# A change to a kernel

A Trainium2 kernel in raw Bass. Each change is traced through the code before it is run; then its result is given, and at the end why.

## The inputs

From the reference program:

~~~python
D_MODEL = 2048
BATCH = 1
SEQ = 256
DEPTH = 2
N_A = DEPTH // 2
N_B = DEPTH - N_A
A_QK_DIM = 128
A_V_DIM = 2 * A_QK_DIM
A_HEADS = D_MODEL // A_V_DIM
A_WIDTH = A_HEADS * A_V_DIM
B_HEAD_DIM = 128
B_HEADS = D_MODEL // B_HEAD_DIM
B_WIDTH = B_HEADS * B_HEAD_DIM
BLOCK = 128
NEG = -1e30
EPS = 1e-5
DN_ALPHA = (2.0 * DEPTH) ** 0.25
DN_BETA = (8.0 * DEPTH) ** -0.25
DEPTH_2 = 1
GRID_W = 64
CTX_LEN = 256
N_MIXERS = 2
S5_GROUP = 16
S5_GROUPS = D_MODEL // S5_GROUP
S5_STATE = 64
S5_DT_MIN = 0.001
S5_DT_MAX = 0.1
HG_HEADS = 16
HG_DK = D_MODEL // HG_HEADS
HG_DV = D_MODEL // HG_HEADS
HG_CHUNK = 32
MLP_HIDDEN = 4 * D_MODEL
NORM_EPS = 1e-6
_drawn_inputs = setup_inputs
def setup_inputs(seed=0):
    out = dict(first_inputs(seed))
    for name, value in second_inputs(seed + 1).items():
        if name != "x":
            out[name + "_2"] = value
    return out
def setup_inputs(seed=0):
    import zlib
    import numpy as np
    out = dict(_drawn_inputs(seed))
    spreads = {}
    factors = {'b_mod': 5.731,
     'a_lam_q1': 7.892,
     'a_lam_k1': 8.0,
     'a_lam_q2': 8.0,
     'a_lam_k2': 6.597,
     'a_subln_g': 25.873,
     'kv_b_mod': 8.0,
     'ctx_2': 83.456,
     'c_ctx_2': 158.848,
     'norm_mix_pre_2': 3.799,
     'norm_mix_post_2': 4.011,
     'norm_mlp_pre_2': 3.584,
     'norm_mlp_post_2': 4.133,
     's5_a_re_2': 200.0,
     's5_a_im_2': 3.732,
     's5_log_dt_2': 4.764,
     's5_b_re_2': 4.348,
     's5_b_im_2': 4.294,
     's5_c_re_2': 4.315,
     's5_c_im_2': 4.269}
    for name, (base, spread) in spreads.items():
        noise = np.random.default_rng([zlib.crc32(name.encode()), seed]).standard_normal(out[name].shape)
        drawn = base * np.exp(spread * noise) if base else spread * noise
        out[name] = __import__('jax').numpy.asarray(drawn.astype(out[name].dtype))
    for name, factor in factors.items():
        out[name] = (out[name] * factor).astype(out[name].dtype)
    return out
~~~

## The kernel

This version passes the check below. Parts that the changes do not touch are left out, as marked.

~~~python
import math
from contextlib import ExitStack
import concourse.bass as bass
from concourse import mybir
F32 = mybir.dt.float32
F32R = mybir.dt.float32r
ALU = mybir.AluOpType
ACT = mybir.ActivationFunctionType
AX = mybir.AxisListType.X
MUL, ADD, SUB, MAX, MIN = ALU.mult, ALU.add, ALU.subtract, ALU.max, ALU.min
D = 2048
KT = 16
# ... lines 13 to 21 left out
class Turns:
    def __init__(self):
        self.at, self.turn, self.had = {}, {}, {}
    def use(self, key, group, dmas=1):
        k = self.turn.get(group, 0)
        self.turn[group] = k + 1
# ... lines 28 to 32 left out
        self.sems, self.n, self.own = sems, {}, None
    def up(self, name):
        self.n[name] = self.n.get(name, 0) + 1
        self.own = (self.sems[name], self.n[name])
        return self.sems[name], 1
# ... lines 38 to 41 left out
MOD_END = {g: max(j for j, (h, _) in enumerate(MODS) if h == g) for g, _ in MODS}
MOD_FIRST = {g: min(j for j, (h, _) in enumerate(MODS) if h == g) for g, _ in MODS}
MOD_GROUPS = sorted(MOD_END, key=MOD_END.get)
MOD_OFF = {"m2": 0, "m2x": 96, "m0": 128, "kv": 176, "m1": 208}
MOD_OF = {"m0s": "m0", "m0g": "m0", "m2a": "m2", "m2b": "m2", "m2c": "m2", "m1s": "m1", "m1g": "m1", "kv": "kv"}
# ... lines 47 to 52 left out
N_PRE, NT, NG = 12, 5, 4
TILES_FIRST, TILES_B, TILE_M2A = 24, 36, 166
U_TILES = 8
G_TILES = {1 + 10 * p + s: (16 * (N_PRE + 1 + p) + 2 * s, 16 * (N_PRE + 1 + p) + 2 * s + 2) for p in range(3) for s in range(8)}
GATE_OUT = {9 + 10 * p: N_PRE + 1 + p for p in range(3)}
# ... lines 58 to 64 left out
def tiles_by(part):
    return TILES_B + -(-(16 * N_PRE - TILES_B) * part // 96)
KK_AFTER = [min(16 * N_PRE, tiles_by(6 * (ch + 1)) + 2) for ch in range(16)]
def mod_done(group):
    return MOD_GROUPS.index(group) + 1
def tables():
    ring, bank = Turns(), Turns()
# ... lines 72 to 82 left out
    def tile(i):
        pn, k = divmod(i, 16)
        if k == 0:
            for b in range(2):
                bank.use(("proj", pn, b), GD if pn < N_PRE else GL)
        if k % 4 == 0:
            ring.use(("proj", pn, k // 4), slots)
# ... lines 90 to 97 left out
    for i in range(16 * N_PRE):
# ... lines 99 to 108 left out
    bank.use(("fu",), GC)
    for i in range(U_TILES):
        tile(16 * N_PRE + i)
    bank.use(("ss", 0), GC)
    for pc in range(8):
        tile(16 * N_PRE + U_TILES + pc)
        bank.use(("u", 0, pc), GC)
# ... lines 116 to 165 left out
    for pc in range(8):
        bank.use(("u", 1, pc), GC)
# ... lines 168 to 184 left out
            for q in range(4):
                bank.use(("bc", "mlp" if n == NS - 3 else "mix", q), GC)
        if n == N_MLP - 1:
            for k in range(8):
                bank.use(("xt", "mlp", k), GA)
    return ring, bank
def build(nc, A, out):
    ctx = ExitStack()
    with ctx:
        ring_t, bank_t = tables()
        names = ["rows", "x", "ctx", "hc", "kk", "lam", "sub", "b", "c", "ar", "ai", "dt", "ms0", "ms1", "cl0", "cl1", "toep", "out", "bcg", "bcb",
# ... lines 196 to 202 stand in the diff
        S = {n: ctx.enter_context(nc.semaphore(n)) for n in names}
        LANDED = [ctx.enter_context(nc.semaphore(f"ring{i}_landed")) for i in range(NSLOT)]
        FILLED = [ctx.enter_context(nc.semaphore(f"bank{i}_filled")) for i in range(7)]
        EMPTIED = [ctx.enter_context(nc.semaphore(f"bank{i}_emptied")) for i in range(7)]
        def landed(*key):
            i, n = ring_t.at[key]
            return LANDED[i], 16 * n
        def filled(*key):
            i, n = bank_t.at[key]
            return FILLED[i], n
        def emptied(*key):
# ... lines 214 to 217 left out
        def bank(*key):
            return banks[bank_t.at[key][0]]
        sb = lambda name, n: ctx.enter_context(nc.sbuf_tensor(name, [128, n], F32))
        sbr = lambda name, n: ctx.enter_context(nc.sbuf_tensor(name, [128, n], F32R))
# ... lines 222 to 230 left out
        st = sb("st", 256)
        cpad = sb("cpad", 512)
        ROWS = sb("mod_rows", 512)
        first = ctx.enter_context(ExitStack())
# ... lines 235 to 239 left out
        BBD = sb1("BBD", 512)
# ... lines 241 to 254 left out
        banks = [ctx.enter_context(nc.psum_tensor(f"bank{i}", [128, 512], F32)) for i in range(8)]
# ... lines 256 to 307 left out
        def M(name, a, n=16):
            return MODC[:, MOD_OFF[name] + a:MOD_OFF[name] + a + n]
# ... lines 310 to 317 left out
        def mod_c(j):
            group = MODS[j][0]
            return slice(1, 3) if group == "m2a" else slice(1, 2) if MOD_OF[group] == "m2" else slice(0, 1)
# ... lines 321 to 340 left out
        bd = BBD[:, :].rearrange("p (d r m) -> p d r m", d=8, r=2)
        win = A["a_w_in"][0]
        GXB = [sm[:, 0:512], reg(R3 + 2560, 512)]
        def stage(pnl):
            i, before = pnl % 3, pnl // 3
            return sm[:, 512 + 512 * i:1024 + 512 * i], f"st{i}", before
        def proj_dst(pnl):
            which, loc = pnl // 8, pnl % 8
            if which < 2:
                return proj_d[which][:, 512 * loc:512 * loc + 512]
            return proj_d[which].rearrange("p (t n) -> p t n", t=2)[:, loc % 2, 512 * (loc // 2):512 * (loc // 2) + 512]
        distm = L1[:, 0:512].rearrange("p (t s) -> p t s", t=2)
        negm = L1[:, 512:1024].rearrange("p (t s) -> p t s", t=2)
# ... lines 354 to 360 stand in the diff
        vmats = [y.rearrange("p (d r m) -> p d r m", d=4, r=2) for y in vrows]
        bls = [(reg(R3, 512), reg(R3 + 512, 512)), (reg(R3 + 1024, 512), reg(R3 + 1536, 512))]
        bt = reg(R3 + 2048, 512)
        stA, stB = SF[:, 0:256], SF[:, 256:512]
        t_1, t_2 = sm[:, 512:768], sm[:, 768:1024]
        def half2(y):
            return y.rearrange("p (r d) -> p r d", r=2)
        xv = tok2(0)
        UL = LT[:, 0:4096].rearrange("p (g c) -> p g c", c=32)
# ... lines 370 to 376 stand in the diff
        to_chunk = sm[:, 1168:1424].rearrange("p (s a t c) -> p s a t c", s=2, a=4, t=2)
        of_row = sm[:, 1696:1704]
        y_mlp_rows = reg(4096, 2048)
        def row_of(run, q):
            return HC[:, q, :].rearrange("p (e g h) -> p e g h", e=2, h=16), HT[run][:, :, :, q, :]
        qT, kT = (kmaj(4096), kmaj(24576)), (kmaj(12288), kmaj(16384))
        vN, gN, oN = (tok2(8192), tok2(0)), (tok2(0), tok2(20480)), (tok2(24576), tok2(20480))
        h_raw = {"q": kmaj(24576), "k": kmaj(16384)}
        bcA, lnG, lnB = reg(24576, 2048), reg(26624, 2048), MSB[:, :]
        res_tmp = sm[:, 0:512]
        exb = [MSB[:, 0:512], MSB[:, 1024:1536]]
        wk = L2[:, 0:1536].rearrange("p (i x) -> p i x", i=3)
# ... lines 389 to 421 left out
        PW, PG = HL[:, 1152:1152 + 512 * NT], WHI[:, 0:512 * NG]
        yN = y_mlp[:, :].rearrange("p (t n) -> p t n", t=2)
        aN = N1[:, :].rearrange("p (t n) -> p t n", t=2)
        SQ = sm[:, 0:1024]
# ... lines 426 to 442 left out
        def tile_hi(i):
            at, n = (PW, NT) if i < 16 * N_PRE else (PG, NG)
# ... lines 445 to 456 left out
        part_no = {key: i + 1 for i, key in enumerate(part_of)}
# ... lines 458 to 470 left out
        def sync_program(sp):
# ... lines 472 to 489 left out
            def tile(i):
                if i % 4 == 0:
                    load(("proj", i // 16), win, 0, 512 * (i // 16), i % 16 // 4)
# ... lines 493 to 496 left out
            for pn in range(N_PRE):
# ... lines 498 to 500 left out
            load_w(("proj", N_PRE), win, 0, 512 * N_PRE)
# ... lines 502 to 511 left out
            sp.wait_ge(S["blm"], 32)
# ... lines 513 to 577 left out
        def gpsimd_program(g):
# ... lines 579 to 601 left out
            for r_, nm in enumerate(("re", "im")):
                by_pair(reg(R1 + 2048 * r_, 2048), A[f"s5_b_{nm}_2"][0].rearrange("d g p h -> d g (p h)"), "b")
            for r_, nm in enumerate(("re", "im")):
# ... lines 605 to 608 left out
            for i, n in enumerate(("a_lam_q1", "a_lam_k1", "a_lam_q2", "a_lam_k2")):
                g.dma_start(lamv[:, 128 * i:128 * i + 128], A[n].to_broadcast([128, 128])).then_inc(S["lam"], 16)
            sent = 1
            for ch in range(16):
# ... lines 613 to 615 left out
                for g2 in range(2):
                    for r_ in range(2):
                        g.tensor_copy(bd[64 * g2:64 * g2 + 64, :, r_, 16 * g2:16 * g2 + 16],
                                      Bb[64 * g2:64 * g2 + 64, r_, d0:d0 + 8, :]
                                      ).then_inc(*o.up("bd" if g2 and r_ else "pool"))
# ... lines 621 to 623 left out
                while sent < N_PRE and 16 * sent + 20 < tiles_by(6 * ch + 6):
# ... lines 625 to 627 left out
                g.wait_ge(S["clm"], ch + 1)
                g.dma_start(dst[:, :, 0, :], clrv[:, :, oo:oo + 128]).then_inc(S[f"cl{ch % 2}"], 16)
                g.dma_start(dst[:, :, 1, :], cliv[:, :, oo:oo + 128]).then_inc(S[f"cl{ch % 2}"], 16)
                if ch == 15:
                    rows = A["ctx_2"][0].rearrange("(c q) (a n) -> a c q n", q=8, a=4)
                    for a_ in range(4):
                        g.dma_start(HC[32 * a_:32 * a_ + 32], rows[a_]).then_inc(S["ctx"], 16)
            for pn in range(sent, N_PRE):
# ... lines 636 to 639 left out
            def masks():
                g.wait_ge(*filled("proj", 15, 1))
                for t2 in range(2):
# ... lines 643 to 653 left out
                    g.affine_select(out=tri[:, t2, :], in_=tri[:, t2, :], compare_op=ALU.is_ge, fill=0.0,
                                    base=-128 * t2, pattern=[[1, 256]], channel_multiplier=-1).then_inc(*o.up("mask"))
            for b in range(32):
                if b in (0, *GATE_OUT):
                    pn = GATE_OUT.get(b, N_PRE)
# ... lines 659 to 683 left out
            for t2 in range(2):
                g.wait_ge(S["ln"], 3 + t2)
                for a_ in range(4):
                    p0 = 32 * a_ + 16 * t2
                    g.dma_start(HC[p0:p0 + 16], xv[:, t2, 512 * a_:512 * a_ + 512]).then_inc(S["hc"], 16)
# ... lines 689 to 691 left out
        def scalar_program(a):
# ... lines 693 to 695 left out
            def copy(dst, src, *to):
                return a.copy(dst, src).then_inc(*(to or o.up("act")))
# ... lines 698 to 700 left out
            def own():
                a.wait_ge(*o.own)
            def rsqrt(dst, var, tmp, r):
                a.wait_ge(S["var"], r + 1)
                act(tmp, var, ACT.Ln)
                own()
                act(dst, tmp, ACT.Exp, *o.up("rs0"), scale=-0.5)
# ... lines 708 to 742 left out
            def finish(n):
# ... lines 744 to 746 left out
                if kind == "q":
                    for j, b in enumerate(bs_):
# ... lines 749 to 751 left out
                elif kind == "g":
                    for j, b in enumerate(bs_):
# ... lines 754 to 757 left out
                elif kind == "k":
                    for j, b in enumerate(bs_):
# ... lines 760 to 762 left out
                elif kind == "v":
                    if p == 0:
                        a.wait_ge(S["x_out"], 16)
                    for j, b in enumerate(bs_):
                        a.wait_ge(*filled("step", n, j))
                        copy(vN[1][:, j, cs], b, *empty("step", n, j))
                elif kind == "value":
                    for j, b in enumerate(bs_):
# ... lines 771 to 774 left out
                elif kind == "gate":
                    for j, b in enumerate(bs_):
# ... lines 777 to 780 left out
                elif kind == "out" and gr == 0:
                    for j, b in enumerate(bs_):
                        a.wait_ge(*filled("step", n, j))
                        copy(yN[:, j, cs], b, *empty("step", n, j))
                elif kind == "in":
                    i = 2 * (4 * gr + p)
                    for j, b in enumerate(bs_):
                        a.wait_ge(*filled("step", n, j))
                        if i:
                            a.wait_ge(S["hid"], i + j - 1)
                        act(SQ[:, 512 * j:512 * j + 512], b, ACT.Relu, *empty("step", n, j))
                    for j in range(2):
# ... lines 793 to 799 stand in the diff
            act(tc[:, 2:4], tc[:, 0:2], ACT.Exp, *o.up("dtexp"))
            def mod(j):
                a.wait_ge(*filled("mod", j))
                if j:
                    a.wait_ge(S["mod_sum"], j)
                copy(ROWS[:, :], bank("mod", j)[:, :], *empty("mod", j))
            for j in range(8):
                mod(j)
            def split_in(which, raw_, acol_, bcol_, n_scol, dst, first=8 * NS):
                for k2 in turned_in(which, raw_, acol_, bcol_, n_scol):
                    if k2 > 1:
                        a.wait_ge(*emptied("xt", which, k2 - 3))
# ... lines 812 to 818 left out
            split_in(0, x_raw, sc1, M("m0", 0), 1, PHk)
            def tile(i):
                if i % 4 == 0:
                    a.wait_ge(*landed("proj", i // 16, i % 16 // 4))
                if i == 16 * N_PRE:
                    a.wait_ge(S["clm"], 16)
                elif i >= 16 * N_PRE + NG:
                    a.wait_ge(*tile_done(i - NG))
                elif NT <= i < 16 * N_PRE:
                    a.wait_ge(*tile_done(i - NT))
                copy(tile_hi(i), tile_raw(i), *o.up("thi"))
# ... lines 830 to 834 left out
            def project(pnl):
# ... lines 836 to 840 left out
                if which == 3:
                    if pnl > 25:
                        a.wait_ge(*emptied("proj", (pnl - 2) // 2, pnl % 2))
                    act(GXB[pnl % 2], b[:, :], ACT.Sigmoid, *o.up("gsig"))
# ... lines 845 to 849 left out
                else:
                    copy(buf, b[:, :], *empty(*key))
            for i in range(16 * N_PRE + NT):
                if i < 16 * N_PRE:
                    tile(i)
                pn, k = divmod(i - NT, 16)
                if pn == 1 and k < 8:
                    state(2 * k)
                    state(2 * k + 1)
                if pn >= 0 and k == 15:
                    project(2 * pn)
                    project(2 * pn + 1)
# ... lines 862 to 868 stand in the diff
                a.wait_ge(S["rstd"], run + 1)
                for q in range(1, 8, 2):
                    src, dst = row_of(run, q)
                    for e in range(2):
                        act(dst[:, e], src[:, e], ACT.Copy, *o.up("turn_a" if e else "act"), scale=rsu[:, q:q + 1])
            for i in range(NG):
                tile(16 * N_PRE + i)
# ... lines 876 to 889 stand in the diff
            project(2 * N_PRE + 1)
            def v_out(key, dst, d0):
                n = dst.shape[-1]
                bv = bank(*key)[:, 0:64 * n].rearrange("p (d r c) -> p d r c", r=2, c=32)
                dv = dst if d0 < 64 else dst[:, ::-1]
                a.wait_ge(*filled(*key))
                for r_ in range(2):
                    copy(dv[:, :, r_, :].rearrange("p k d -> p d k"), bv[:, :, r_, :],
                         *(empty(*key) if r_ else o.up("act")))
            for b in range(33):
                if b in GATE_OUT:
                    project(2 * GATE_OUT[b])
                    project(2 * GATE_OUT[b] + 1)
                if 1 < b < 32:
                    a.wait_ge(S[f"ms{b % 2}"], 16 * (b // 2))
                    a.wait_ge(*filled("vc", b - 2))
                for r in range(2 if b < 32 else 0):
                    a.wait_ge(*filled("bl", b, r))
                    copy(vmats[b % 2][:, :, r, :], bank("bl", b, r)[:, :].rearrange("p (d m) -> p d m", d=4), *empty("bl", b, r))
                for i in range(*G_TILES.get(b + 1, (0, 0))):
                    tile(i)
                if b:
# ... lines 912 to 917 stand in the diff
                if 0 <= t - 4 < 16:
                    i = t - 4
                    h, t2 = i // 2, i % 2
                    b = bank("ao", i)
                    a.wait_ge(*filled("ao", i))
                    copy(oN[0][:, t2, 256 * h:256 * h + 256], b[:, 0:256])
                    own()
                    act(MSB[:, 1792:2048], b[:, 0:256], ACT.Square, *empty("ao", i),
                        accum_out=ssq_a[:, 2 * h + t2:2 * h + t2 + 1])
                if 0 <= t - 1 < 16:
                    i = t - 1
# ... lines 929 to 931 left out
                        act(p[:, c, :], p[:, c, :], ACT.Exp, *o.up("aexp" if c else "act"), bias=s_[:, c:c + 1],
                            accum_out=s_[:, 2 + c:3 + c])
            rsqrt(st[:, 192:208], ssq_a, st[:, 224:240], 1)
            for h in range(4):
                w_hi(h)
            to_T(0)
            bcast("m0g", bcA)
            for n in range(N_W1):
                if n == N_Q:
                    rsqrt(st[:, 6:8], st[:, 4:6], st[:, 8:10], 2)
                    for j in MOD_AT_LN[0]:
# ... lines 943 to 948 stand in the diff
                    act(tz, tz, ACT.Exp)
                    own()
                    act(tz, tz, ACT.Ln, *o.up("zl"), bias=1.0)
                round_of(n, n in (N_Q - 1, N_W1 - 1))
                if n in MOD_AT_STEP:
                    mod(MOD_AT_STEP[n])
            for t in range(35):
                if 0 <= t - 2 < 32:
                    i = t - 2
                    w_ = 128 * (i % 2 + 1)
                    a.wait_ge(*filled("ft", i))
# ... lines 960 to 978 left out
            for t2 in range(2):
                a.wait_ge(S["ln"], 3 + t2)
                act(y_mlp_rows, xv[:, t2, :], ACT.Square, *o.up("sq" if t2 else "act"), accum_out=ss_lat[:, t2:t2 + 1])
# ... lines 982 to 984 left out
            turn(1)
# ... lines 986 to 1037 left out
                    a.wait_ge(S["gx"], q + 1)
                    act(e_, e_, ACT.Sigmoid, *o.up("gs"), scale=2.0 * GELU_C)
                    a.wait_ge(S["gz"], q + 1)
                    in_hi(HHk, zT, q)
                if t < 4:
                    if t == 0:
                        a.wait_ge(*emptied("z", 6))
                    own()
                    act(reg(8192 + 1024 * t, 1024), reg(4096 + 1024 * t, 1024), ACT.Square, *o.up("gq"))
            for n in range(N_GLU, N_MLP):
                round_of(n)
                if n == N_GLU + 2:
# ... lines 1050 to 1055 stand in the diff
                a.wait_ge(S["xres"], t2 + 1)
                own()
                act(junk_mix, xv[:, t2, :], ACT.Square, *o.up("xsq"), accum_out=st[:, 2 + t2:3 + t2])
            rsqrt(st[:, 0:1], st[:, 2:3], st[:, 4:5], 6)
            rsqrt(st[:, 1:2], st[:, 3:4], st[:, 5:6], 7)
            a.wait_ge(S["xn"], 1)
            split_in("mlp", raw, pcol, M("m2", 48), 4, HHk)
            for n in range(N_MLP, NS):
                round_of(n)
                if n in MOD_AT_STEP:
                    mod(MOD_AT_STEP[n])
                if n == NS - 3:
# ... lines 1068 to 1073 left out
        def vector_program(v):
            o = Order(S)
            def tt(dst, x, y, op, *to):
                return v.tensor_tensor(dst, x, y, op).then_inc(*(to or o.up("dve")))
            def ts(dst, x, s1, s2, o1, o2, *to):
                if s2 is None:
                    return v.tensor_scalar(dst, x, s1, None, o1).then_inc(*(to or o.up("dve")))
                return v.tensor_scalar(dst, x, s1, s2, o1, o2).then_inc(*(to or o.up("dve")))
# ... lines 1082 to 1084 left out
            def copy(dst, src, *to):
                return v.tensor_copy(dst, src).then_inc(*(to or o.up("dve")))
# ... lines 1087 to 1091 left out
            def own():
                v.wait_ge(*o.own)
            def newton(dst, var, tmp, r, *to):
                v.wait_ge(S["rs0"], r + 1)
                tt(tmp, dst, dst, MUL)
                own()
                tt(tmp, tmp, var, MUL)
                own()
                ts(tmp, tmp, -0.5, 1.5, MUL, ADD)
                own()
                tt(dst, dst, tmp, MUL, *to)
            def turned_in(which, dst, acol_, bcol_):
                for k2 in range(0, 8, 2):
# ... lines 1105 to 1107 left out
                    for j in range(2):
                        k = 2 * k2 + j
                        ts(dst[:, k, :], bank("xt", which, k2)[:, 256 * j:256 * j + 256], acol_[:, k:k + 1], bcol_[:, k:k + 1],
# ... lines 1111 to 1144 left out
            def finish(n):
# ... lines 1146 to 1148 left out
                if kind in ("wout0", "wout1"):
                    for j, b in enumerate(bs_):
# ... lines 1151 to 1156 left out
                        v.bn_stats(bs[:, j, p, :], xv[:, j, cs]).then_inc(*o.up("dve"))
                elif kind == "g":
                    for j, b in enumerate(bs_):
# ... lines 1160 to 1166 left out
                elif kind == "out" and gr:
                    for j, b in enumerate(bs_):
# ... lines 1169 to 1173 left out
                elif kind == "in":
                    i = 2 * (4 * gr + p)
                    for j in range(2):
                        sq = SQ[:, 512 * j:512 * j + 512]
                        v.wait_ge(*emptied("step", n, j))
                        tt(sq, sq, sq, MUL, *o.up("relu2"))
# ... lines 1180 to 1198 left out
            def project(pnl):
# ... lines 1200 to 1204 left out
                v.wait_ge(S["gsig"], pnl - 23)
# ... lines 1206 to 1215 left out
            ts(ctmp, C("c", 0, 48), -80.0, None, MAX, None, *o.up("cin"))
            v.wait_ge(S["cexp"], 1)
            ts(ctmp, ctmp, 1.0, None, ADD, None)
# ... lines 1219 to 1227 left out
            def discretise():
# ... lines 1229 to 1232 left out
                for g in range(2):
                    h = slice(g * 64, g * 64 + 64)
                    ts(zr[:, h], are[:, h], tc[:, 2 + g:3 + g], sc0, MUL, MUL)
                    ts(zi[:, h], aim[:, h], tc[:, 2 + g:3 + g], sc0, MUL, MUL)
                own()
                ts(wr, zr, 1.0 / 6, 1.0, MUL, ADD)
                ts(wi, zi, 1.0 / 6, None, MUL, None)
                for n in (5, 4, 3, 2):
# ... lines 1241 to 1252 left out
                    ts(wr, ta, 1.0 / n, 1.0, MUL, ADD)
                    ts(wi, tb, 1.0 / n, None, MUL, None)
# ... lines 1255 to 1268 left out
                for _ in range(DOUBLINGS):
# ... lines 1270 to 1277 left out
                    ts(wi, wi, 2.0, None, MUL, None)
# ... lines 1279 to 1301 left out
                ts(lbr, wr, 1.0, None, ADD, None)
# ... lines 1303 to 1312 left out
                for tau in range(9):
                    for r_, cur in enumerate((curr, curi)):
# ... lines 1315 to 1321 left out
                    if tau == 8:
                        copy(LR8[:, 0:128], curr)
                        copy(LR8[:, 128:256], curr)
                        ts(LS8[:, 0:128], curi, -1.0, None, MUL, None)
# ... lines 1326 to 1340 left out
            for _ in discretise():
                pass
            mod_bias("m0s")
            own()
            ts(sc1, M("m0", 16), 1.0, None, ADD, None, *o.up("scol"))
            split_in(0, x_raw, sc1, M("m0", 0), PHk, PLk, "pre")
            split = {"n": 0}
            def tiles(n):
                for i in range(split["n"], n):
                    v.wait_ge(S["thi"], i + 1)
                    tt(tile_lo(i), tile_raw(i), tile_hi(i), SUB, *o.up("tlo"))
                    if i == TILE_M2A:
# ... lines 1353 to 1358 stand in the diff
                return x.unsqueeze(2).to_broadcast([128, 128, 16])
            tiles(TILES_FIRST)
            v.wait_ge(*emptied("st", "b", 7))
            own()
            tt(tmpb, bT[:, 1], bcw(tci), MUL)
            tiles(TILES_FIRST + 2)
            v.wait_ge(*filled("st", "c", 7))
            tt(Bb[:, 0], bT[:, 0], bcw(tcr), MUL)
            tiles(TILES_FIRST + 4)
            own()
            tt(Bb[:, 0], Bb[:, 0], tmpb, SUB)
            tiles(TILES_FIRST + 6)
            own()
            tt(tmpb, bT[:, 0], bcw(tci), MUL)
            tiles(TILES_FIRST + 8)
            tt(Bb[:, 1], bT[:, 1], bcw(tcr), MUL)
            tiles(TILES_FIRST + 10)
            own()
            tt(Bb[:, 1], Bb[:, 1], tmpb, ADD, *o.up("Bbar"))
            tiles(TILES_B)
            v.wait_ge(S["sub"], 16)
            ts(SUBG[:, :], SUBG[:, :], 1.0 - LAM_INIT, None, MUL, None)
# ... lines 1381 to 1422 left out
            for ch in range(16):
# ... lines 1424 to 1426 left out
                for part in cmul(cT[:, 0], cT[:, 1], L1v, 8, 9, 8 * ch, *cl_bufs[ch % 2], ct, True, "clm"):
                    tiles(tiles_by(6 * ch + part))
# ... lines 1429 to 1435 left out
            v.reduce_sum(ls[:, 1:2], lamv[:, 256:384], AX).then_inc(*o.up("lamx"))
            v.wait_ge(S["lame"], 1)
            tt(nlam, ls[:, 3:4], ls[:, 2:3], SUB)
            own()
            ts(nlam, nlam, -LAM_INIT, None, ADD, None)
# ... lines 1441 to 1443 left out
            def u_piece(run, pc):
                gs = slice(16 * pc, 16 * pc + 16)
                v.wait_ge(*filled("u", run, pc))
                y = u_of[run][:, gs, :]
                tt(y, bank("u", run, pc)[:, :].rearrange("p (g c) -> p g c", g=16), by_group(run, 0, gs), MUL, *empty("u", run, pc))
                own()
                tt(y, y, by_group(run, 1, gs), ADD, *o.up("u_made"))
            def u_norm(run):
                v.wait_ge(*filled("ss", run))
                copy(varu, bank("ss", run)[:, 0:8], *empty("ss", run))
                own()
                ts(varu, varu, 1.0 / D, 1e-6, MUL, ADD, *o.up("var"))
                newton(rsu, varu, tmpu, (0, 4)[run], *o.up("rstd"))
            def turn(run):
                v.wait_ge(S["rstd"], run + 1)
                for q in range(0, 8, 2):
                    src, dst = row_of(run, q)
# ... lines 1461 to 1479 stand in the diff
            def bl(b):
                if b > 1:
                    v.wait_ge(*filled("bl", b - 2, 1))
                for _ in cmul(Bb[:, 0], Bb[:, 1], L2v, 4, 8, 4 * b, *bls[b % 2], bt, False, "blm"):
                    pass
            bl(0)
            bl(1)
            tiles(G_TILES[1][1])
            for b in range(1, 32):
                if b in GATE_OUT:
                    project(2 * GATE_OUT[b])
# ... lines 1491 to 1493 left out
                if b + 1 in G_TILES:
                    tiles(G_TILES[b + 1][1])
# ... lines 1496 to 1516 left out
            v.wait_ge(S["mask"], 2)
            for t in range(20):
# ... lines 1519 to 1525 left out
                if 0 <= t - 2 < 16:
# ... lines 1527 to 1532 left out
                    ts(p[:, 0, :], p[:, 0, :], s_[:, 4:5], None, MUL, None)
# ... lines 1534 to 1550 left out
            ts(ssq_a, ssq_a, 1.0 / 256, 1e-5, MUL, ADD, *o.up("var"))
# ... lines 1552 to 1563 left out
            def layer_norm(l):
                mv = st[:, 0:4].rearrange("p (t s) -> p t s", t=2)
                own()
                for t2 in range(2):
                    v.bn_aggr(mv[:, t2, :], bs[:, t2, :, :].rearrange("p c s -> p (c s)")).then_inc(*o.up("dve"))
                own()
                ts(st[:, 4:6], mv[:, :, 1], 1e-5, None, ADD, None, *o.up("var"))
# ... lines 1571 to 1582 left out
            for n in range(N_W1):
                if n == N_Q:
# ... lines 1585 to 1587 left out
                    ts(sc1, M("m1", 16), 1.0, None, ADD, None, *o.up("scol"))
                    split_in("q", h_raw["q"], sc1, M("m1", 0), AHk, ALk, N_Q, 8 * n)
                    scan_ctx(2)
                elif n == N_K:
# ... lines 1592 to 1594 left out
                    ts(sc1, M("kv", 16), 1.0, None, ADD, None, *o.up("scol"))
                    split_in("k", h_raw["k"], sc1, M("kv", 0), AHk, ALk, N_K)
# ... lines 1597 to 1601 left out
                    ts(tz, zz, -1.0, None, MUL, None)
                    own()
                    tt(tz, tz, zz, MIN, *o.up("zt"))
                    ts(lf, zz, 0.0, None, MIN, None)
# ... lines 1606 to 1614 left out
            ts(nFT[0:16, :], bank("nFT")[0:16, 0:256], -1.0, None, MUL, None, *empty("nFT"))
# ... lines 1616 to 1655 left out
            v.wait_ge(S["sq"], 2)
            for t2 in range(2):
                ts(ss_rows[:, t2, :], of_row, ss_lat[:, t2:t2 + 1], None, MUL, None, *o.up("ss_rows"))
            u_norm(1)
            v.wait_ge(S["hc"], 16 * 8)
            turn(1)
            for pc in range(8):
                u_piece(1, pc)
# ... lines 1664 to 1693 left out
            for t in range(6):
# ... lines 1695 to 1701 left out
                if t < 4:
                    z, e_ = reg(4096 + 1024 * t, 1024), reg(8192 + 1024 * t, 1024)
                    v.wait_ge(S["gq"], t + 1)
                    ts(e_, e_, 0.044715, 1.0, MUL, ADD)
# ... lines 1706 to 1709 left out
            tt(pcol, M("m2", 32), C("npost"), MUL, *o.up("pcol"))
# ... lines 1711 to 1723 left out
            ts(st[:, 2:4], st[:, 2:4], 1.0 / D, 1e-6, MUL, ADD, *o.up("var"))
# ... lines 1725 to 1730 left out
            for t2 in range(2):
                v.wait_ge(S["xsq"], t2 + 1)
                ts(st[:, 2 + t2:3 + t2], st[:, 2 + t2:3 + t2], 1.0 / D, 1e-6, MUL, ADD, *o.up("var"))
                newton(st[:, t2:t2 + 1], st[:, 2 + t2:3 + t2], st[:, 4 + t2:5 + t2], 6 + t2)
                own()
                ts(yN[:, t2, :], xv[:, t2, :], st[:, t2:t2 + 1], None, MUL, None, *o.up("xn" if t2 else "dve"))
            stt(pcol, M("m2", 64), 1.0, C("mpre"), ADD, MUL, *o.up("scol"))
            split_in("mlp", raw, pcol, M("m2", 48), HHk, HLk, N_MLP)
            for n in range(N_MLP, NS):
                round_of(n)
                if n == max(MOD_AT_STEP) + 1:
                    mod_bias("m2c")
                    own()
                    tt(pcol2, M("m2", 80), C("mpost"), MUL, *o.up("pcol"))
            row = row_mlp
            for t2 in range(2):
                v.wait_ge(S["xsq"], 3 + t2)
                ts(st[:, 2 + t2:3 + t2], st[:, 2 + t2:3 + t2], 1.0 / D, 1e-6, MUL, ADD, *o.up("var"))
# ... lines 1749 to 1753 left out
        def tensor_program(p):
            def mm(dst, l_, r_, start, stop):
                return p.matmul(dst, l_, r_, start=start, stop=stop, skip_group_check=True)
# ... lines 1757 to 1764 left out
            def sums(j):
# ... lines 1766 to 1771 left out
                for i in range(4):
                    c0 = 256 + 2 * (nt + i) if group == "m2a" else mod_base(j) + i
                    t = mm(MB0[:, c0:c0 + c_.stop - c_.start], ROWS[:, 128 * i:128 * i + 128], sel[:, c_], True, True)
                t.then_inc(S["mod_sum"], 1)
            def mod(j):
                if j and j - 1 not in [MOD_END[g_] for g_ in SUMMED]:
                    sums(j - 1)
                for q in range(4):
# ... lines 1780 to 1783 left out
                    for i in range(4):
                        t = mm(bank("mod", j)[32 * i:32 * i + 32, :], cwide[:, 4 * q + i, :], w[:, i, :], q == 0, q == 3)
# ... lines 1786 to 1806 left out
            def bcast(which, colap):
                for q in range(4):
                    room("bc", which, q)
                    for j in range(4):
                        k = 4 * q + j
                        t = mm(bank("bc", which, q)[:, 128 * j:128 * j + 128],
                               colap[:, k:k + 1].to_broadcast([128, 128]), ident[:, :], True, True)
                    t.then_inc(*fill("bc", which, q))
            def multiply(n):
# ... lines 1816 to 1819 left out
                for r in range(8):
# ... lines 1821 to 1829 left out
                    if kind in TURNED:
                        for cb in range(4):
                            blk = slice(128 * cb, 128 * cb + 128)
                            dst = step_banks(n)[cb // 2][:, 256 * (cb % 2):256 * (cb % 2) + 256]
                            for s in range(2):
                                k = 2 * r + s
                                for m, (wx, ax) in enumerate(((w_hi, a_hi), (w_hi, a_lo), (w_lo, a_hi))):
                                    t = mm(dst, wx[:, s, blk], ax[:, k, :], k == 0 and m == 0 and cb % 2 == 0, k == KT - 1 and m == 2)
                            if r == 7 and cb % 2:
                                t.then_inc(*fill("step", n, cb // 2))
                    else:
                        for j in range(2):
                            blk = slice(128 * j, 128 * j + 128)
                            for s in range(2):
                                k = 2 * r + s
                                for m, (wx, ax) in enumerate(((w_hi, a_hi), (w_lo, a_hi), (w_hi, a_lo))):
                                    t = mm(step_banks(n)[j], ax[:, k, blk], wx[:, s, :], k == 0 and m == 0, k == KT - 1 and m == 2)
# ... lines 1847 to 1850 left out
            def pre_tile(i):
# ... lines 1852 to 1857 left out
                p.wait_ge(S["tlo"], i + 1)
                w_hi, w_lo = tile_hi(i), tile_lo(i)
                for b in range(2):
                    if pn < 8:
                        for cb in (2 * b, 2 * b + 1):
                            blk = slice(128 * cb, 128 * cb + 128)
                            dst = bank("proj", pn, b)[:, 256 * (cb % 2):256 * (cb % 2) + 256]
                            for m, (wx, ax) in enumerate(((w_hi, PHk), (w_hi, PLk), (w_lo, PHk))):
                                t = mm(dst, wx[:, blk], ax[:, k, :], k == 0 and m == 0 and cb % 2 == 0, k == KT - 1 and m == 2)
                    else:
                        blk = slice(128 * b, 128 * b + 128)
                        for m, (wx, ax) in enumerate(((w_hi, PHk), (w_lo, PHk), (w_hi, PLk))):
                            t = mm(bank("proj", pn, b)[:, :], ax[:, k, blk], wx, k == 0 and m == 0, k == KT - 1 and m == 2)
# ... lines 1871 to 1881 left out
            for j in range(8):
# ... lines 1883 to 1886 left out
                if j == 4:
                    p.wait_ge(S["lam_cols"], 1)
                    room("lam")
                    for i, s_ in enumerate((cr, ci, lbr, lbi)):
# ... lines 1891 to 1894 left out
            def state(i):
# ... lines 1896 to 1899 left out
                for j in range(4):
                    h = 4 * h4 + j
                    for g2 in range(2):
                        src = craw[:, r_, g2, h, :] if i >= 8 else braw[:, r_, g2, :, h]
                        t = mm(bank("st", w, i % 8)[64 * g2:64 * g2 + 64, 128 * j:128 * j + 128], src, ident[:, :], True, True)
                t.then_inc(*fill("st", w, i % 8))
            def corners(ch):
# ... lines 1907 to 1909 left out
                p.wait_ge(S["bd"], ch + 1)
                p.wait_ge(S["clm"], ch + 1)
                bv = bank("kk", ch)[:, 0:256].rearrange("p (a x) -> p a x", a=2)
                for i in range(8):
                    dst = bv[32 * (i % 4):32 * (i % 4) + 32, i // 4, :]
                    mm(dst, bd[:, i, 0, :], clrv[:, i, ko:ko + 128], True, False)
                    t = mm(dst, bd[:, i, 1, :], cliv[:, i, ko:ko + 128], False, True)
                t.then_inc(*fill("kk", ch))
            for pn in range(N_PRE):
# ... lines 1919 to 1928 left out
            def u_turn(run, pc):
                a_, e = pc // 2, pc % 2
                at = slice(32 * a_, 32 * a_ + 32)
                if pc == 0:
                    p.wait_ge(S["turn_v"], 4 * (run + 1))
                    p.wait_ge(S["turn_a"], 4 * (run + 1))
                room("u", run, pc)
                for j in range(16):
                    t = p.transpose(bank("u", run, pc)[:, 32 * j:32 * j + 32], HT[run][at, e, j, :, :].rearrange("p q h -> p (q h)"),
                                    ident[at, at])
                t.then_inc(*fill("u", run, pc))
            def u_sums(run):
# ... lines 1941 to 1946 stand in the diff
                    for t2 in range(2):
                        t = mm(bank("ss", 1)[:, 0:8], to_chunk[:, t2].rearrange("p a t c -> p (a t c)"), ss_rows[:, t2, :],
                               t2 == 0, t2 == 1)
                    t.then_inc(*fill("ss", 1))
# ... lines 1951 to 1964 stand in the diff
            def v_chunk(key, mv, Uv, d0):
                n = mv.shape[1]
                bv = bank(*key)[:, 0:64 * n].rearrange("p (d r c) -> p d r c", r=2, c=32)
                room(*key)
                for dd in range(n):
                    gp = (d0 + dd) % 64
                    for r_ in range(2):
                        for g2 in range(2):
                            t = mm(bv[64 * g2:64 * g2 + 64, dd, r_, :], mv[:, dd, r_, 64 * g2:64 * g2 + 64],
                                   Uv[:, gp + 64 * g2, :], True, True)
                t.then_inc(*fill(*key))
            for b in range(33):
                if b < 32:
                    p.wait_ge(S["blm"], b + 1)
# ... lines 1979 to 1985 left out
                if b:
                    p.wait_ge(*emptied("bl", b - 1, 1))
                    if b == 1:
                        p.wait_ge(S["u_made"], 8)
# ... lines 1990 to 1994 left out
            for t_ in range(20):
                if 0 <= t_ - 4 < 16:
# ... lines 1997 to 2002 left out
                    for s in range(t2 + 1):
                        t = mm(bank("ao", i)[:, 0:256], a_av(i)[:, 128 * s:128 * s + 128], vN[0][:, s, 256 * h:256 * h + 256],
# ... lines 2005 to 2013 left out
                if t_ < 16:
# ... lines 2015 to 2017 left out
                    for c in range(2):
                        t = mm(bank("as", t_)[:, 256 * c:256 * c + w_], qT[0][:, 2 * h + c, 128 * t2:128 * t2 + 128],
# ... lines 2020 to 2023 left out
            bcast("m0g", M("m0", 32))
            for n in range(N_W1):
# ... lines 2026 to 2030 left out
                elif n == N_K:
# ... lines 2032 to 2036 left out
                    for t2 in range(2):
                        for k in range(KT):
                            t = mm(bank("zf")[:, 16 * t2:16 * t2 + 16], h_raw["k"][:, k, 128 * t2:128 * t2 + 128], zw[:, k, :],
# ... lines 2040 to 2046 left out
            for s in range(2):
                t = mm(bank("nFT")[0:16, 0:256], lf[:, s, :], tri[:, s, :], s == 0, s == 1)
            t.then_inc(*fill("nFT"))
            room("FN")
            for t2 in range(2):
                for s in range(t2 + 1):
                    t = mm(bank("FN")[:, 16 * t2:16 * t2 + 16], tri[:, s, 128 * t2:128 * t2 + 128], lf[:, s, :], s == 0, s == t2)
            t.then_inc(*fill("FN"))
            p.wait_ge(*emptied("FN"))
            for t_ in range(35):
                if 0 <= t_ - 3 < 32:
# ... lines 2058 to 2061 left out
                    for s in range(t2 + 1):
                        t = mm(bank("fo", i)[:, 0:128], a_av(i)[:, 128 * s:128 * s + 128], vN[1][:, s, 128 * h:128 * h + 128],
# ... lines 2064 to 2072 left out
                if t_ < 32:
# ... lines 2074 to 2079 left out
                    mm(b[:, 0:w_], qT[1][:, h, 128 * t2:128 * t2 + 128], kT[1][:, h, 0:w_], True, False)
                    mm(b[:, 0:w_], ident[0:16, h:h + 1].to_broadcast([16, 128]), nFT[0:16, 0:w_], False, True
# ... lines 2082 to 2086 left out
            bcast("m1g", M("m1", 32))
# ... lines 2088 to 2092 left out
            u_sums(1)
            for pc in range(8):
                u_turn(1, pc)
            p.wait_ge(S["u_made"], 16)
# ... lines 2097 to 2102 left out
            for f in range(2):
                p.wait_ge(S["copied"], 32 * (f + 1))
                for i in range(8):
# ... lines 2106 to 2113 left out
                    for j in range(4):
                        gg = 4 * g4 + j
                        gp = 4 * (8 * f + i) + j
                        for d_ in range(2):
                            for r_ in range(2):
                                mm(b[0:64, 128 * j:128 * j + 128], SbD[:, r_, 64 * d_ + gp, :, :].rearrange("p g c -> p (g c)"),
                                   cl[:, d_, j, r_, :], d_ == 0 and r_ == 0, False)
                        for g2 in range(2):
                            t = mm(b[32 * g2:32 * g2 + 32, 128 * j:128 * j + 128], UL[:, gp + 64 * g2, :], wt[:, 2 * gg + g2, :],
# ... lines 2123 to 2147 left out
        block = ctx.enter_context(nc.Block())
# ... lines 2149 to 2182 left out
~~~

## The check

Each version is built for the chip and then run in the instruction-level simulator with its race detector on. The run must end, and the outputs must be finite and agree with the reference within bounds. A version can fail by a data race, a semaphore race, a deadlock, NaN or inf, wrong values, a read of memory that it has not written, or a refusal by the build. The simulator fills memory that was never written with NaN and refuses most reads of bytes that still belong to an earlier tile.

## Change 1, to the kernel above

~~~diff
--- before.py
+++ after.py
@@ -196,7 +196,7 @@
                  "zf", "x_out", "x_back", "st0", "st1", "st2", "p0", "p1", "p2", "p3", "x1",
                  "dve", "act", "pool",
                  "ident", "cin", "cexp", "cact", "dtexp", "lam_cols", "scol", "mod_sum", "mod_bias", "Bbar", "taken", "half",
-                 "tile", "thi", "tlo", "gsig", "bd", "clm", "mask", "lamx", "lame", "acol", "sq", "var", "rs0", "rstd", "u_made", "fu", "ss_rows", "turn_v", "turn_a", "blm",
+                 "tile", "thi", "tlo", "gsig", "bd", "clm", "mask", "lamx", "lame", "acol", "sq", "sq_even", "var", "rs0", "rstd", "u_made", "fu", "ss_rows", "turn_v", "turn_a", "blm",
                  "amax", "aexp", "amix", "on", "res", "ln", "gsil", "zt", "zl", "lf", "fmax", "fexp", "step", "copied",
                  "zeroed", "gq", "gx", "gs", "gz", "oth", "hhi", "hlo", "whi", "wlo", "gated", "gsq", "relu2", "hidhi", "hid",
                  "pcol", "xn", "xres", "xsq"]
@@ -354,7 +354,6 @@
         tri = L1[:, 1024:1536].rearrange("p (t s) -> p t s", t=2)
         ls = st[:, 100:104]
         nlam = st[:, 104:105]
-        acol, acol2 = st[:, 64:80], st[:, 80:96]
         U = reg(R1, 4096).rearrange("p (g c) -> p g c", c=32)
         Vc = reg(R5, 8192).rearrange("p (k r d) -> p k r d", k=32, r=2)
         vrows = [MSB[:, 0:1024], MSB[:, 1024:2048]]
@@ -370,7 +369,9 @@
         HC = reg(R6, 4096).rearrange("p (q n) -> p q n", q=8)
         HT = [reg(off, 4096).rearrange("p (e g q h) -> p e g q h", e=2, g=16, q=8) for off in (R3, 24576)]
         u_of, FU, FU_made = (U, UL), (reg(R5 + 3712, 256), LT[:, 4096:4352]), L1[:, 2048:2304]
-        u_cols = (acol, M("m2x", 0), acol2, M("m2", 0))
+        u_cols = st[:, 128:192]
+        acol, u_shift, acol2, u_shift2 = (st[:, 128 + 16 * i:144 + 16 * i] for i in range(4))
+        ssq6, ssmv = st[:, 208:232].rearrange("p (q s) -> p q s", q=4), st[:, 232:240].rearrange("p (q s) -> p q s", q=4)
         spread = MSB[:, 1024:2048].rearrange("p (b q h) -> p b q h", b=8, q=8)
         ssu, varu, rsu, tmpu = (st[:, 16 + 8 * i:24 + 8 * i] for i in range(4))
         ss_lat, ss_rows = st[:, 48:50], sm[:, 1152:1168].rearrange("p (t q) -> p t q", t=2)
@@ -793,7 +794,9 @@
                         a.wait_ge(S["relu2"], i + j + 1)
                         copy(DHk[:, 4 * p + 2 * j:4 * p + 2 * j + 2, :],
                              SQ[:, 512 * j:512 * j + 512].rearrange("p (k n) -> p k n", k=2), *o.up("hidhi"))
+            logs = "natural_log_exp_and_others"
             a.dma_start(x0, A["x"][0].rearrange("(t p) n -> p t n", p=128)).then_inc(S["x"], 16)
+            a.preload_act_table_set(logs)
             a.wait_ge(S["cin"], 1)
             act(ctmp, ctmp, ACT.Exp, *o.up("cexp"), scale=-1.0)
             a.wait_ge(S["dt"], 64)
@@ -862,7 +865,7 @@
                     if pn in MOD_AT_PRE:
                         mod(MOD_AT_PRE[pn])
             def square(q):
-                if q:
+                if q > 1:
                     own()
                 act(MSB[:, 0:512], HC[:, q, :], ACT.Square, *o.up("sq" if q == 7 else "act"), accum_out=ssu[:, q:q + 1])
             def turn(run):
@@ -876,14 +879,17 @@
             a.wait_ge(S["lamx"], 1)
             act(ls[:, 2:4], ls[:, 0:2], ACT.Exp, *o.up("lame"))
             a.wait_ge(S["ctx"], 16 * 4)
-            for q in range(8):
+            for q in range(1, 8, 2):
                 square(q)
-                tile(16 * N_PRE + NG + q)
+            tile(16 * N_PRE + NG)
+            tile(16 * N_PRE + NG + 1)
             rsqrt(rsu, varu, tmpu, 0)
+            for i in range(NG + 2, U_TILES + 1):
+                tile(16 * N_PRE + i)
             for s in range(2):
                 a.wait_ge(S[f"cl{s}"], 16 * 16)
             turn(0)
-            for i in range(NG + 8, 16):
+            for i in range(U_TILES + 1, 16):
                 tile(16 * N_PRE + i)
             project(2 * N_PRE)
             a.wait_ge(*filled("u", 0, 7))
@@ -912,6 +918,7 @@
                     v_out(("vc", b - 1), Vc[:, :, :, 4 * b - 4:4 * b], 4 * b - 4)
                 if b in MOD_AT_BL:
                     mod(MOD_AT_BL[b])
+            a.preload_act_table_set(logs)
             for s in range(2):
                 a.wait_ge(S[f"ms{s}"], 16 * 16)
             for t in range(20):
@@ -943,6 +950,7 @@
                         mod(j)
                     split_in("q", h_raw["q"], sc1, M("m1", 0), 2, AHk, 8 * n)
                 elif n == N_K:
+                    a.preload_act_table_set(logs)
                     a.wait_ge(*filled("step", N_K - 1, 1))
                     split_in("k", h_raw["k"], sc1, M("kv", 0), 3, AHk)
                     a.wait_ge(S["zt"], 1)
@@ -1050,6 +1058,7 @@
                     bcast("mix", row_mix)
                 if n % 2 == 0 and n > N_GLU:
                     squares((n - N_GLU) // 2 - 1)
+            a.preload_act_table_set(logs)
             squares(3)
             rsqrt(st[:, 0:2], st[:, 2:4], st[:, 4:6], 5)
             for t2 in range(2):
@@ -1353,6 +1362,8 @@
                         mod_bias("m2a")
                         own()
                         stt(acol, M("m2x", 16), 1.0, C("npre"), ADD, MUL)
+                        copy(u_shift, M("m2x", 0))
+                        copy(u_shift2, M("m2", 0))
                         stt(acol2, M("m2", 16), 1.0, C("npre"), ADD, MUL, *o.up("acol"))
                 split["n"] = n
             def bcw(x):
@@ -1461,19 +1472,35 @@
                     for e in range(2):
                         ts(dst[:, e], src[:, e], rsu[:, q:q + 1], None, MUL, None, *o.up("turn_v" if e else "dve"))
             copy(spread, ident[:, :].rearrange("p (b h) -> p b h", h=16).unsqueeze(2).to_broadcast([128, 8, 8, 16]), *o.up("fu"))
-            tiles(16 * N_PRE + U_TILES)
+            tiles(16 * N_PRE + NG)
             v.wait_ge(*filled("fu"))
             for i in range(4):
                 copy((FU[0], FU_made)[i // 2][:, 128 * (i % 2):128 * (i % 2) + 128].rearrange("p (k b) -> p b k", b=8),
-                     bank("fu")[:, 128 * i:128 * i + 128].rearrange("p (b k) -> p b k", b=8),
+                     bank("fu")[:, :].rearrange("p (b i k) -> p i b k", b=8, i=4)[:, i],
                      *(empty("fu") if i == 3 else o.up("dve")))
+            v.wait_ge(S["ctx"], 16 * 4)
+            for q in range(4):
+                v.bn_stats(ssq6[:, q, :], HC[:, 2 * q, :]).then_inc(*o.up("dve"))
+            tiles(16 * N_PRE + NG + 1)
+            own()
+            for q in range(4):
+                v.bn_aggr(ssmv[:, q, :], ssq6[:, q, :]).then_inc(*o.up("dve"))
+            own()
+            even = ssu.rearrange("p (q e) -> p q e", e=2)[:, :, 0]
+            tt(even, ssmv[:, :, 0], ssmv[:, :, 0], MUL)
+            own()
+            tt(even, even, ssmv[:, :, 1], ADD)
+            own()
+            ts(even, even, 512.0, None, MUL, None, *o.up("sq_even"))
+            tiles(16 * N_PRE + NG + 2)
             u_norm(0)
+            tiles(16 * N_PRE + U_TILES + 1)
             for s in range(2):
                 v.wait_ge(S[f"cl{s}"], 16 * 16)
+            turn(0)
             v.wait_ge(S["kk"], 16)
-            turn(0)
             for pc in range(8):
-                tiles(16 * N_PRE + U_TILES + pc + 1)
+                tiles(16 * N_PRE + U_TILES + min(pc + 3, 8))
                 u_piece(0, pc)
             project(2 * N_PRE)
             project(2 * N_PRE + 1)
@@ -1941,6 +1968,7 @@
                 room("ss", run)
                 if run == 0:
                     p.wait_ge(S["sq"], 1)
+                    p.wait_ge(S["sq_even"], 1)
                     mm(bank("ss", 0)[:, 0:8], sel[:, :], ssu, True, True).then_inc(*fill("ss", 0))
                 else:
                     p.wait_ge(S["ss_rows"], 2)
@@ -1951,14 +1979,13 @@
             p.wait_ge(S["acol"], 1)
             p.wait_ge(S["fu"], 1)
             room("fu")
-            for i, x in enumerate(u_cols):
-                for b in range(8):
-                    t = mm(bank("fu")[:, 128 * i + 16 * b:128 * i + 16 * b + 16], spread[:, b, :, :].rearrange("p q h -> p (q h)"), x,
-                           True, True)
+            for b in range(8):
+                t = mm(bank("fu")[:, 64 * b:64 * b + 64], spread[:, b, :, :].rearrange("p q h -> p (q h)"), u_cols, True, True)
             t.then_inc(*fill("fu"))
             for i in range(U_TILES):
                 pre_tile(16 * N_PRE + i)
-            u_sums(0)
+                if i == NG - 1:
+                    u_sums(0)
             for pc in range(8):
                 pre_tile(16 * N_PRE + U_TILES + pc)
                 u_turn(0, pc)
~~~

### Trace

1. The hunks in diff order.
   - One semaphore name, `sq_even`.
   - `acol`/`acol2` leave `st[:, 64:96]`. `u_cols` becomes `st[:, 128:192]`, cut into `acol` 128:144, `u_shift` 144:160, `acol2` 160:176, `u_shift2` 176:192. `ssq6` is `st[:, 208:232]`, `ssmv` is 232:240.
   - Scalar queue: a `preload_act_table_set(logs)` at the start, and three or so more later.
   - `square(q)`: `own()` only for q > 1; only odd q are run on scalar.
   - Scalar order becomes squares, tiles 196 and 197, `rsqrt`, tiles 198 to 200, `turn(0)`, tiles 201 to 207.
   - Vector: two copies beside `acol`; a new view of bank `fu`; `bn_stats`/`bn_aggr` for even q; `u_norm(0)`, `turn(0)` and the `kk` wait move; the split runs further ahead.
   - Tensor: `u_sums` waits `sq_even`; `fu` takes 8 matmuls instead of 32; `u_sums(0)` moves to after tile 195.

2. `u_cols` contents. The old tuple was (acol, M("m2x",0), acol2, M("m2",0)). The new slices lie in the same order, each written in the TILE_M2A block after `mod_bias("m2a")` and `own()`. The last write carries `acol`, and tensor waits `S["acol"], 1`. Do the two new copies land before that increment? They precede the `stt` on the Vector queue, which the Trainium skill's VectorE page describes as running one op after the other, each held until the pipe empties. The earlier `stt(acol)` was covered by the same count. Every one of the 64 columns is written before the read.

3. The `fu` layout. Matmul b writes `[64*b : 64*b+64]` with `spread[:, b]` (128 x 128) as stationary and 64 moving columns, so column 64b+16i+k holds column k of piece i. The view `(b i k) -> p i b k` with b=8, i=4 gives k=16, 512 in total; `[:, i]` is [128, 8, 16] with steps 64 and 1. The destination `(k b) -> p b k` is [128, 8, 16] too. For b=7, i=3, the columns are 496 to 511, the end of the bank. Every matmul has start True; per the skill's PSUM page a first matmul clears bits and not data, so earlier slices stay. The values match the former layout.

4. Even squares. HC row 2q has 512 elements. `bn_stats` gives 6 numbers into `ssq6[:, q, :]`, and `bn_aggr` gives mean and variance, the form that `layer_norm` uses. mean² + var, times 512, is the sum of squares. Even columns 0, 2, 4, 6 of `ssu` come from vector and 1, 3, 5, 7 from scalar `accum_out`. All eight are written before the sum: tensor waits both `sq` 1 and `sq_even` 1. The later `sq` 2 count on vector is unchanged, since only q == 7 raises it in this stage.

5. Do the two engines race inside `ssu`? The bytes are disjoint. A stride-2 access beside single columns resembles `row_of`, where scalar and vector write interleaved q rows of HT at the same time; that shows strided accesses are not treated as whole ranges.

6. Same-engine reads. After the four `bn_stats` comes `tiles(197)`, which emits the split of tile 196, then `own()`. That waits the `tlo` increment of an instruction later than the `bn_stats`, on the same queue. Each following dependent step has an `own()`: before `tt(even...)`, before the ADD, before the `ts`. The four `bn_aggr` write separate pairs. HC is read after `ctx` reaches 64, and its later rewrite by gpsimd waits `S["ln"]`, raised by vector much later.

7. `square(1)` without `own()`: the old q = 0 also had none, and it is scalar's first use of `MSB[:, 0:512]`. For q = 3, `own()` waits the `act` count of q = 1. `spread` sits at MSB 1024 and up.

8. Deadlock up to the norm. Scalar copies 192 to 195. Vector splits to 195 and waits `fu`; tensor has `acol` and `fu`, fills it, and runs tiles 192 to 195, then `u_sums(0)`. Scalar: squares, then tile 196 needs tile 192 done, 197 needs 193. Vector: `tiles(197)` needs `thi` of 196; then `sq_even`; `tiles(198)` needs 197; then `u_norm`. Tensor's `u_sums` needs only `sq`, `sq_even` and a bank. None of these depends on a tile past 197. `var` reaches 1, scalar's `rsqrt` gives `rs0`, newton gives `rstd`. No cycle.

9. Bank turns. `tables()` hands out `fu`, then tiles 192 to 199, then `ss` 0. Tiles 196 to 199 have k = 4 to 7, so no `proj` bank is handed out, only a ring slot at k = 4. The order within GC stays fu, ss, u. Should `ss` take the bank of `fu`, vector has already emptied it before `tiles(197)`.

10. Deadlock past the norm. Scalar tile 198 needs 194 done, 199 needs 195, 200 needs 196; tensor can do 196 and 197 after `u_sums`, their splits being out. Vector `tiles(201)` covers 198 to 200. Both turns follow, `turn_v` and `turn_a` each reach 4, and `u_turn(0, 0)` comes after tile 200. At piece pc, vector wants tile 202+pc, whose scalar copy needs tile 198+pc done. For pc = 0 that is 198, before `u_turn(0, 0)`. For pc = 3 it is 201, which tensor passed before `u_turn(0, 2)`, whose result piece 2 consumed. For pc = 5 it is tile 207 needing 203, passed before `u_turn(0, 4)`'s end at 204. For pc = 6 and 7, min gives 8 and nothing is added. All 16 tiles are copied exactly once on scalar: 4 + 2 + 3 + 7.

11. `turn(0)` now precedes `wait_ge(S["kk"], 16)`. Does `kk` guard HT[0]? HT[0] is `reg(R3, 4096)` with q inside g, so scalar's odd rows already spread over that whole region, and scalar waits only `cl0`, `cl1` and `rstd`. If `kk` guarded it, scalar would have been unguarded before. `u_piece`, which writes U at R1, still stands after the wait. The `cl` waits still stand before vector's turn.

12. Neighbours in `st`. `ssu`..`tmpu` are 16:48, `ss_lat` 48:50, `ls`/`nlam` 100:105; 192:208 and 224:240 serve `rsqrt` number 1 later, behind a `var` count that vector raises after its own reads. Holders of 128:192 in the omitted declarations are not shown.

13. The table preloads name a set that holds exp and ln, which fits the Exp/Ln uses that follow. They touch no tensor and no semaphore. Whether the builder takes the call is not shown. One more semaphore is small.

14. Weighing. Values, order and slot counts all close. The riskiest new access is tensor's read of `ssu` written by two engines, closed by `p.wait_ge(S["sq_even"], 1)` beside the `sq` wait. What remains is an unseen user of `st[:, 128:192]` and the preload call. The forecast is that the version passes.

Verdict before the run: it passes the check (chance of passing: 85 in 100).

### Result

The version passed the check. It also gave the right result on a Trainium2 chip.

## Why change 1 passed

A near version deadlocked:

~~~text
DeadlockException: Deadlock detected!
simulate(): machine quiescent with 56 timeline(s) still parked — deadlock:
  core 0 I-13442: parked on SemWait { wait: SyncWait { sync_type: semaphore, id: 157, ant_name: Some("sq_even"), wait_mode: sem_ge_imm, wait_value: Some(1), wait_reg: None }, receive_overhead_ns: 29 }
  core 0 I-13461
~~~

From that version to this one:

~~~diff
--- before.py
+++ after.py
@@ -919,4 +919,5 @@
                 if b in MOD_AT_BL:
                     mod(MOD_AT_BL[b])
+            a.preload_act_table_set(logs)
             for s in range(2):
                 a.wait_ge(S[f"ms{s}"], 16 * 16)
@@ -950,4 +951,5 @@
                     split_in("q", h_raw["q"], sc1, M("m1", 0), 2, AHk, 8 * n)
                 elif n == N_K:
+                    a.preload_act_table_set(logs)
                     a.wait_ge(*filled("step", N_K - 1, 1))
                     split_in("k", h_raw["k"], sc1, M("kv", 0), 3, AHk)
@@ -1057,4 +1059,5 @@
                 if n % 2 == 0 and n > N_GLU:
                     squares((n - N_GLU) // 2 - 1)
+            a.preload_act_table_set(logs)
             squares(3)
             rsqrt(st[:, 0:2], st[:, 2:4], st[:, 4:6], 5)
@@ -1470,5 +1473,5 @@
                         ts(dst[:, e], src[:, e], rsu[:, q:q + 1], None, MUL, None, *o.up("turn_v" if e else "dve"))
             copy(spread, ident[:, :].rearrange("p (b h) -> p b h", h=16).unsqueeze(2).to_broadcast([128, 8, 8, 16]), *o.up("fu"))
-            tiles(16 * N_PRE + U_TILES)
+            tiles(16 * N_PRE + NG)
             v.wait_ge(*filled("fu"))
             for i in range(4):
@@ -1480,4 +1483,5 @@
                 v.bn_stats(ssq6[:, q, :], HC[:, 2 * q, :]).then_inc(*o.up("dve"))
             tiles(16 * N_PRE + NG + 1)
+            own()
             for q in range(4):
                 v.bn_aggr(ssmv[:, q, :], ssq6[:, q, :]).then_inc(*o.up("dve"))
~~~

The weak point is the new ring among three queues before the norm. Tensor now runs `u_sums(0)` right after tile 195 and stops at `p.wait_ge(S["sq_even"], 1)`. Scalar copies tiles 196 and 197, then stops in `rsqrt(rsu, varu, tmpu, 0)` until vector's `u_norm(0)` raises `var`, which needs bank `ss` filled. Vector must therefore raise `sq_even` without needing any tile past 197. The line `tiles(16 * N_PRE + NG)` ensures that: it ends with tile 195, and between it and `sq_even` only `tiles(16 * N_PRE + NG + 1)`, tile 196, is split.

The near version had `tiles(16 * N_PRE + U_TILES)` there, which runs through tile 199. For tile 198 it waits for `thi` 199. Scalar gives that copy only after `rsqrt`, which waits for `var`; `var` needs the `ss` sum, and tensor waits for `sq_even`, which stands behind the same `tiles` call. The message shows I-13442 parked on `sq_even` at value 1; the only wait on that semaphore in the diff is tensor's in `u_sums(0)`. The rule comes from the code: each queue issues in its written order, so a producer must not stand behind a wait that is fed only after its consumer has passed its own wait on that producer.

The trace in hindsight. The forecast was right. Step 8 decided it: `tiles(197)`, `sq_even`, `tiles(198)`, then the norm, with nothing needed past tile 197. Step 10's counts hold when recounted: 4 + 2 + 3 + 7 = 16 copies.

Step 2 is false in "each held until the pipe empties": the VectorE page says that a next op that is not held starts earlier, and that the DRAIN is no data-visibility fence. The race detector found nothing wrong with the two copies before the `stt` that raises `acol`.

Step 12 left open what the left-out lines hold, and step 13 whether the builder takes the call; the result settles that the preload calls build and that using `st[:, 128:192]` does no harm here. Step 11 argued from scalar's waits, and step 5 from a likeness to `row_of`.

To carry over. When a reduction is moved earlier in a tile pipeline spread over several queues, list for each queue the last tile it must handle before the new semaphore is raised. Then check that no producer of that semaphore waits for a tile whose copy stands behind the reduction's result.
